# A change to a kernel

A Trainium2 kernel in Tile for eight cores. Each change is traced through the code before it is run; then its result is given, and at the end why.

## The inputs

From the reference program:

~~~python
D_MODEL = 1024
BATCH = 1
SEQ = 256
DEPTH = 2
ATT_HEADS = 8
ATT_KV_HEADS = 2
HEAD_DIM = 64
WINDOW = 128
ATT_BLOCK = 128
ATT_WIDTH = ATT_HEADS * HEAD_DIM
KV_WIDTH = ATT_KV_HEADS * HEAD_DIM
CONV_WIDTH = 512
CONV_K = 3
POOL_SIZES = (2, 4, 8, 16)
POOL_GROUP = 128
POOL_WIDTH = 512
SGU_GROUPS = 4
SGU_CHUNK = 128
SGU_WIDTH = 512
SGU_GROUP = SGU_WIDTH // SGU_GROUPS
N_BRANCH = 4
BRANCH_WIDTH = 512
IN_COLS = ATT_WIDTH + 2 * KV_WIDTH + 3 * CONV_WIDTH + POOL_WIDTH + 2 * SGU_WIDTH + N_BRANCH * D_MODEL
FFN_HIDDEN = 2816
N_EXPERTS = 8
TOP_K = 2
N_DENSE = (DEPTH + 1) // 2
N_MOE = DEPTH // 2
RMS_EPS = 1e-6
NEG_INF = -1e30
kernel_name = "hybrid_gated_multimixer_moe_trunk"
_drawn_inputs = setup_float32
def setup_float32(seed: int = 0) -> dict:
    key = jax.random.key(0)
    ks = jax.random.split(key, 24)
    nrm = lambda k, shape, scale: jax.random.normal(k, shape, jnp.float32) * scale
    gain = lambda k, shape: 1.0 + 0.05 * jax.random.normal(k, shape, jnp.float32)
    return {
        "x": nrm(ks[0], (BATCH, SEQ, D_MODEL), 1.0),
        "ln_mix_g": gain(ks[1], (DEPTH, D_MODEL)),
        "w_in": nrm(ks[2], (DEPTH, D_MODEL, IN_COLS), D_MODEL ** -0.5),
        "attn_sinks": nrm(ks[3], (DEPTH, ATT_HEADS), 1.0),
        "conv_w": nrm(ks[4], (DEPTH, CONV_K, CONV_WIDTH), CONV_K ** -0.5),
        "pool_w": nrm(ks[5], (DEPTH, len(POOL_SIZES), POOL_GROUP, POOL_GROUP), POOL_GROUP ** -0.5),
        "pool_scale": gain(ks[6], (DEPTH, POOL_WIDTH)),
        "sgu_w": nrm(ks[7], (DEPTH, SGU_GROUPS, SGU_CHUNK, SGU_CHUNK), SGU_CHUNK ** -0.5),
        "sgu_b": gain(ks[8], (DEPTH, SGU_GROUPS, SGU_CHUNK)),
        "w_branch": nrm(ks[9], (DEPTH, N_BRANCH, BRANCH_WIDTH, D_MODEL), BRANCH_WIDTH ** -0.5),
        "w_out": nrm(ks[10], (DEPTH, D_MODEL, D_MODEL), D_MODEL ** -0.5),
        "ln_ffn_g": gain(ks[11], (DEPTH, D_MODEL)),
        "dense_w_gate": nrm(ks[12], (N_DENSE, D_MODEL, FFN_HIDDEN), D_MODEL ** -0.5),
        "dense_w_up": nrm(ks[13], (N_DENSE, D_MODEL, FFN_HIDDEN), D_MODEL ** -0.5),
        "dense_w_down": nrm(ks[14], (N_DENSE, FFN_HIDDEN, D_MODEL), FFN_HIDDEN ** -0.5),
        "router_w": nrm(ks[15], (N_MOE, D_MODEL, N_EXPERTS), D_MODEL ** -0.5),
        "router_b": nrm(ks[16], (N_MOE, N_EXPERTS), 0.01),
        "moe_w_gate": nrm(ks[17], (N_MOE, N_EXPERTS, D_MODEL, FFN_HIDDEN), D_MODEL ** -0.5),
        "moe_w_up": nrm(ks[18], (N_MOE, N_EXPERTS, D_MODEL, FFN_HIDDEN), D_MODEL ** -0.5),
        "moe_w_down": nrm(ks[19], (N_MOE, N_EXPERTS, FFN_HIDDEN, D_MODEL), FFN_HIDDEN ** -0.5),
        "ln_final_g": gain(ks[20], (D_MODEL,)),
    }
def setup_float32(seed=0):
    import zlib
    import numpy as np
    out = dict(_drawn_inputs(seed))
    spreads = {}
    factors = {'attn_sinks': 2.871, 'router_b': 6.418}
    for name, (base, spread) in spreads.items():
        noise = np.random.default_rng([zlib.crc32(name.encode()), seed]).standard_normal(out[name].shape)
        drawn = base * np.exp(spread * noise) if base else spread * noise
        out[name] = __import__('jax').numpy.asarray(drawn.astype(out[name].dtype))
    for name, factor in factors.items():
        out[name] = (out[name] * factor).astype(out[name].dtype)
    return out
def setup_inputs():
    return {k: jnp.asarray(v).astype(jnp.bfloat16) for k, v in setup_float32(0).items()}
~~~

## The kernel

This version passes the check below.

~~~python
import ml_dtypes
import numpy as np
import concourse.bass as bass
from concourse import mybir
F32 = mybir.dt.float32
BF = mybir.dt.bfloat16
ALU = mybir.AluOpType
ACTF = mybir.ActivationFunctionType
AX = mybir.AxisListType
D = 1024
S = 256
IN_COLS = 7936
COL_Q, COL_K, COL_V, COL_C, COL_P, COL_U, COL_SV, COL_G = 0, 512, 640, 768, 2304, 2816, 3328, 3840
FH = 352
EH = 2816
NHT = 22
CAP = 96
EPS = 1e-6
ALL = ("core_a", "core_b", "hbm")
PAIR = ("core_a", "core_b")
def input_shard_spec():
    return {
        "attn_sinks": (None, ALL),
        "conv_w": (None, None, ALL),
        "pool_w": (None, PAIR, None, "hbm"),
        "pool_scale": (None, ALL),
        "sgu_w": (None, PAIR, None, None),
        "sgu_b": (None, PAIR, None),
        "w_branch": (None, "hbm", None, PAIR),
        "w_out": (None, None, ALL),
        "ln_ffn_g": (None, ALL),
        "dense_w_gate": (None, None, ALL),
        "dense_w_up": (None, None, ALL),
        "dense_w_down": (None, ALL, None),
        "moe_w_gate": (None, ALL, None, None),
        "moe_w_up": (None, ALL, None, None),
        "moe_w_down": (None, ALL, None, None),
    }
def _tables():
    p = np.arange(128)[:, None]
    f = np.arange(128)[None, :]
    ident = (p == f).astype(np.float32)
    neg = -1e30
    m_prev = np.where(f > p, 0.0, neg)
    m_cur = np.where(f <= p, 0.0, neg)
    amask = np.concatenate([m_cur, m_prev, m_cur], axis=1)
    upper = (p <= f).astype(np.float32)
    strict = (p < f).astype(np.float32)
    tab = np.concatenate([ident, amask, upper, strict], axis=1)
    bands = []
    t = np.arange(256)[None, :]
    s = np.arange(256)[:, None]
    for w in (2, 4, 8, 16):
        cnt = np.minimum(t + 1, w)
        m = ((s <= t) & (s > t - w)) / cnt - (s == t)
        bands.append(np.concatenate([m[:128, :128], m[:128, 128:], m[128:, 128:]], axis=1))
    bands = np.concatenate(bands, axis=1)
    f32 = np.broadcast_to(np.arange(256)[None, :], (128, 256))
    sel = np.concatenate([np.broadcast_to(np.eye(8)[e][None, :], (128, 8)) for e in range(8)], axis=1)
    return (tab.astype(ml_dtypes.bfloat16), bands.astype(ml_dtypes.bfloat16),
            np.ascontiguousarray(f32, dtype=np.float32), np.ascontiguousarray(sel, dtype=np.float32))
def kernel(tc, ins, outs):
    nc = tc.nc
    out = outs[0]
    pe, dve, act, pool_e, sp = nc.tensor, nc.vector, nc.scalar, nc.gpsimd, nc.sync
    pid = sp.partition_id()
    tab_np, bands_np, f32_np, sel_np = _tables()
    tab_d = nc.inline_tensor(tab_np, name="tab_c")
    bands_d = nc.inline_tensor(bands_np, name="bands_c")
    f32_d = nc.inline_tensor(f32_np, name="f32_c")
    sel_d = nc.inline_tensor(sel_np, name="sel_c")
    import contextlib
    es = contextlib.ExitStack()
    ET = mybir.EngineType
    with es:
        cst = es.enter_context(tc.sbuf_pool(name="cst", bufs=1))
        exch = es.enter_context(tc.sbuf_pool(name="exch", bufs=1))
        wts = es.enter_context(tc.sbuf_pool(name="wts", bufs=1))
        wk = es.enter_context(tc.sbuf_pool(name="wk", bufs=1))
        wk2 = es.enter_context(tc.sbuf_pool(name="wk2", bufs=2))
        ps = es.enter_context(tc.psum_pool(name="ps", bufs=1))
        cnt = [0]
        def T(pool, shape, dt=BF, name=None, tag=None, **kw):
            cnt[0] += 1
            nm = f"{name}_{cnt[0]}"
            return pool.tile(shape, dt, name=nm, tag=tag or nm, **kw)
        def mm(dt=F32, shape=None):
            return T(ps, shape or [128, 512], dt, name="mm", tag="mm", bufs=4)
        def sm(dt=F32, shape=None):
            return T(ps, shape or [128, 512], dt, name="sm", tag="sm", bufs=2)
        r_br = T(exch, [128, 8, 256], name="r_br")
        r_mg = T(exch, [128, 2, 8, 256], name="r_mg")
        r_x = T(exch, [128, 8, 256], name="r_x")
        r_st = T(exch, [128, 8, 2], F32, name="r_st")
        r_a2a = T(exch, [128, 8, 256], name="r_a2a")
        r_y = r_mg[:].rearrange("p i r f -> p (i r f)")[:, 0:1024].rearrange("p (r f) -> p r f", r=8)
        r_f = r_br[:]
        AG = dict(repeat="R p f -> S p R f")
        A2A = dict(rearrange="R p S f -> S p R f")
        NSEM = 18
        cc = es.enter_context(tc.collective(replica_groups=[list(range(8))],
                                            shared_outs=[r_br[:], r_mg[:], r_x[:], r_st[:], r_a2a[:]], sems=NSEM))
        nsem = [0]
        es.enter_context(tc.manual_schedule(engines={ET.PE, ET.DVE, ET.Activation, ET.Pool, ET.SP}))
        def send(dst, src, kind):
            sem = cc.sems[nsem[0]]
            nsem[0] += 1
            n = cc.remote_dma_broadcast_einops(dst, src, remote_sem=sem, **kind)
            return sem, n, dst
        def land(tok):
            cc.wait_inc(tok[0], tok[1], acquire=[tok[2]])
        SYNC = mybir.DependencyInfo(mybir.DependencyClass.Sync, mybir.DependencyReason.DATA)
        def load(out_, in_, gate=None):
            i = sp.dma_start(out=out_, in_=in_)
            if gate is not None:
                tc.add_manual_dep(i.ins, gate.ins.name, SYNC, reason="load order")
        def mul(out_, a, b):
            return dve.tensor_tensor(out=out_, in0=a, in1=b, op=ALU.mult)
        XT = 45056 + 19 * 4096
        xin = T(wts, [128, 2, D], name="xin", offset=XT + 4096)
        for b in range(2):
            load(xin[:, b], ins["x"][0, b * 128:b * 128 + 128])
        tab = T(cst, [128, 768], name="tab")
        ident, amask, upper, strict = tab[:, 0:128], tab[:, 128:512], tab[:, 512:640], tab[:, 640:768]
        act.dma_start(out=tab[:], in_=tab_d[:, :])
        gmix = T(cst, [128, 8], name="gmix")
        act.dma_start(out=gmix[:], in_=ins["ln_mix_g"][0].rearrange("(k p) -> p k", p=128),
                      allow_slow_non_contiguous=True)
        ones = T(cst, [128, 128], name="ones")
        dve.memset(ones[:], 1.0)
        onesf = T(cst, [128, 128], F32, name="onesf")
        dve.memset(onesf[:], 1.0)
        identf = T(cst, [128, 128], F32, name="identf")
        W_FFN = 24 * 1024 + 512
        WGU = 22 * 2048
        class MixW:
            pass
        def proj_tiles(w):
            w.w1 = T(wts, [128, 8, 384], name="w1", offset=0)
            w.w2 = T(wts, [128, 8, 256], name="w2", offset=6144)
        def rest_tiles(w):
            w.w3 = T(wts, [128, 8, 2, 256], name="w3", offset=10240)
            w.wb = T(wts, [128, 8, 256], name="wb", offset=18432)
            w.wo = T(wts, [128, 8, 128], name="wo", offset=22528)
        queue = []
        def feed(n, gate=None):
            for _ in range(n):
                queue.pop(0)(gate)
        def load_proj(w, l):
            src = ins["w_in"][l].rearrange("(k p) c -> p k c", p=128)
            def cols(dst, off, n):
                queue.append(lambda gate: load(dst, src[:, :, bass.ds(off, n)], gate))
            cols(w.w1[:, :, 0:64], pid * 64 + COL_Q, 64)
            cols(w.w1[:, :, 128:192], (pid // 4) * 64 + COL_K, 64)
            cols(w.w1[:, :, 64:128], pid * 64 + COL_C, 64)
            cols(w.w1[:, :, 192:256], pid * 64 + (COL_C + 512), 64)
            cols(w.w2[:, :, 0:64], (pid // 4) * 64 + COL_V, 64)
            cols(w.w2[:, :, 64:192], (pid // 2) * 128 + COL_P, 128)
            cols(w.w2[:, :, 192:256], pid * 64 + COL_SV, 64)
            cols(w.w1[:, :, 320:384], pid * 64 + (COL_C + 1024), 64)
            cols(w.w1[:, :, 256:320], pid * 64 + COL_U, 64)
        def load_gates(w, l, j, gate=None):
            src = ins["w_in"][l].rearrange("(k p) c -> p k c", p=128)
            load(w.w3[:, :, j, :],
                 src[:, :, bass.ds((pid % 2) * 2048 + (pid // 2) * 256 + (COL_G + j * 1024), 256)], gate)
        def load_branch(w, l, j, gate=None):
            load(w.wb[64 * j:64 * j + 64], ins["w_branch"][l, j].rearrange("(r p) c -> p r c", p=64), gate)
        def load_out(w, l, gate=None):
            load(w.wo[:], ins["w_out"][l].rearrange("(k p) c -> p k c", p=128), gate)
        mw0 = MixW()
        proj_tiles(mw0)
        rest_tiles(mw0)
        load_proj(mw0, 0)
        feed(9)
        load_gates(mw0, 0, 0)
        load_gates(mw0, 0, 1)
        load_branch(mw0, 0, 0)
        load_branch(mw0, 0, 1)
        load_out(mw0, 0)
        ppid = pool_e.partition_id()
        snk = T(cst, [128, 2], name="snk")
        pool_e.dma_start(out=snk[:], in_=ins["attn_sinks"].rearrange("l h -> h l").broadcast_to([128, 2]),
                         allow_slow_non_contiguous=True)
        convw = T(cst, [128, 2, 3], name="convw")
        pool_e.dma_start(out=convw[64:128], in_=ins["conv_w"].rearrange("l j c -> c l j"),
                         allow_slow_non_contiguous=True)
        sgw = T(cst, [128, 2, 128], name="sgw")
        pool_e.dma_start(out=sgw[:], in_=ins["sgu_w"].rearrange("l g t s -> t (l g) s"))
        sgb = T(cst, [1, 2, 128], name="sgb")
        pool_e.dma_start(out=sgb[:], in_=ins["sgu_b"].rearrange("l g t -> g l t"))
        bands = T(cst, [128, 384], name="bands")
        pool_e.dma_start(out=bands[:], in_=bands_d[:, bass.ds((ppid // 2) * 384, 384)])
        plw = T(cst, [128, 2, 64], name="plw")
        pool_e.dma_start(out=plw[:], in_=ins["pool_w"].rearrange("l g c d -> c (l g) d"))
        pls = T(cst, [64, 2], name="pls")
        pool_e.dma_start(out=pls[:], in_=ins["pool_scale"].rearrange("l c -> c l"), allow_slow_non_contiguous=True)
        xown = T(cst, [128, 2, 128], name="xown")
        gow = T(cst, [128, 4], name="gow")
        sel = T(cst, [128, 8], F32, name="sel")
        rw = T(cst, [128, 8, 8], name="rw")
        rb = T(cst, [128, 8], name="rb")
        gfin = T(cst, [128, 128], name="gfin")
        iota = T(cst, [128, 256], F32, name="iota")
        def late_params(gate):
            load(xown[:], ins["x"][0].rearrange("(b p) d -> p b d", p=128)[:, :, bass.ds(pid * 128, 128)], gate)
            sp.dma_start(out=gow[:, 0:2], in_=ins["ln_ffn_g"].rearrange("l p -> p l"), allow_slow_non_contiguous=True)
            sp.dma_start(out=gow[:, 2:3], in_=ins["ln_mix_g"][1:2].rearrange("l p -> p l")[bass.ds(pid * 128, 128)],
                         allow_slow_non_contiguous=True)
        def router_params(gate):
            load(sel[:], sel_d[:, bass.ds(pid * 8, 8)], gate)
            load(rw[:], ins["router_w"][0].rearrange("(k p) e -> p k e", p=128), gate)
            load(rb[:], ins["router_b"].broadcast_to([128, 8]), gate)
            load(gfin[:], ins["ln_final_g"][None, :][:, bass.ds(pid * 128, 128)].broadcast_to([128, 128]), gate)
            load(iota[:], f32_d[:, :], gate)
        late_params(None)
        negid = T(cst, [128, 128], name="negid")
        iotm = T(cst, [128, 256], F32, name="iotm")
        mhalf = T(cst, [128, 2], F32, name="mhalf")
        pool_e.memset(mhalf[:], -0.5)
        zpad = T(cst, [128, 258], name="zpad")
        pool_e.memset(zpad[:], 0.0)
        scrap = T(ps, [128, 512], F32, name="scrap", tag="scrap")
        def warm(n, after=None):
            for _ in range(n):
                pe.matmul(scrap[:], lhsT=ident, rhs=tab[:, 128:640], start=True, stop=True)
        gmixf = T(cst, [128, 8], F32, name="gmixf")
        dve.tensor_copy(gmixf[:], gmix[:])
        dve.tensor_copy(identf[:], ident)
        ssq = T(cst, [128, 2], F32, name="ssq")
        x0g = T(wts, [128, 8, 256], name="x0g", offset=XT + 8192)
        for b in range(2):
            junk = T(wts, [128, D], name="junk", offset=XT + b * 2048)
            act.activation(junk[:], xin[:, b], ACTF.Square, accum_out=ssq[:, b:b + 1])
        for k in range(0, 8, 2):
            tp = mm(BF, [128, 1024])
            for kk in range(2):
                for b in range(2):
                    pe.transpose(tp[:, kk * 256 + b * 128:kk * 256 + b * 128 + 128],
                                 xin[:, b, (k + kk) * 128:(k + kk + 1) * 128], ident)
            for kk in range(2):
                if kk:
                    act.activation(x0g[:, k + kk], tp[:, kk * 256:kk * 256 + 256], ACTF.Copy,
                                   scale=gmixf[:, k + kk:k + kk + 1])
                else:
                    dve.tensor_scalar(out=x0g[:, k + kk], in0=tp[:, kk * 256:kk * 256 + 256],
                                      scalar1=gmixf[:, k + kk:k + kk + 1], scalar2=None, op0=ALU.mult)
        def make_rstd(ssq_ap, out_=None):
            r = out_ if out_ is not None else T(wk2, [128, 2], F32, name="rstd", tag="rstd")
            dve.tensor_scalar(out=r[:], in0=ssq_ap, scalar1=1.0 / D, scalar2=EPS, op0=ALU.mult, op1=ALU.add)
            pool_e.tensor_tensor(out=r[:], in0=r[:], in1=mhalf[:], op=ALU.pow)
            return r
        def make_rbc(r):
            p = sm()
            for b in range(2):
                dgr = T(wk2, [128, 128], F32, name="dgr", tag="dgr")
                dve.tensor_scalar(out=dgr[:], in0=identf, scalar1=r[:, b:b + 1], scalar2=None, op0=ALU.mult)
                pe.matmul(p[:, b * 128:b * 128 + 128], lhsT=onesf, rhs=dgr[:], start=True, stop=True)
            bc = T(wk2, [128, 256], F32, name="rbc", tag="rbc")
            act.copy(bc[:], p[:, 0:256])
            return bc
        def ssq_landed():
            s_ = T(wk2, [128, 2], F32, name="ssx", tag="ssx")
            dve.tensor_reduce(out=s_[:], in_=r_st[:].rearrange("p r b -> p b r"), axis=AX.X, op=ALU.add)
            return s_
        xres = T(cst, [128, 256], F32, name="xres")
        xresg = T(cst, [128, 256], F32, name="xresg")
        gowf = T(cst, [128, 4], F32, name="gowf")
        hgow = T(cst, [128, 4], F32, name="hgow")
        snkn = T(cst, [128, 2], F32, name="snkn")
        snkf = T(cst, [128, 2], F32, name="snkf")
        plsf = T(cst, [64, 2], F32, name="plsf")
        rbf = T(cst, [128, 8], F32, name="rbf")
        cvf = T(cst, [128, 2, 3], F32, name="cvf")
        diag = []
        wsT = []
        def softmax_consts():
            dve.tensor_copy(snkf[:], snk[:])
            dve.tensor_scalar(out=snkn[:], in0=snk[:], scalar1=-1.0, scalar2=None, op0=ALU.mult)
            dve.tensor_copy(cvf[64:128], convw[64:128])
            for l in range(2):
                dg = T(cst, [128, 3, 64], name="cdiag")
                for j in range(3):
                    pool_e.tensor_scalar(out=dg[64:128, j], in0=tab[64:128, 64:128], scalar1=cvf[64:128, l, j:j + 1],
                                         scalar2=None, op0=ALU.mult)
                diag.append(dg)
        def sgu_consts():
            tp_ = sm(BF, [128, 1024])
            for l in range(2):
                pe.transpose(tp_[:, l * 128:128 + l * 128], sgw[:, l], ident)
            for l in range(2):
                w = T(cst, [128, 128], name="wsT")
                mul(w[:], tp_[:, l * 128:128 + l * 128], upper)
                wsT.append(w)
            dve.tensor_copy(plsf[:], pls[:])
        def residual_consts():
            tp_ = sm(BF, [128, 1024])
            for b in range(2):
                pe.transpose(tp_[:, b * 128:b * 128 + 128], xown[:, b], ident)
            dve.tensor_copy(gowf[:, 0:3], gow[:, 0:3])
            dve.tensor_scalar(out=hgow[:, 0:3], in0=gow[:, 0:3], scalar1=0.5, scalar2=None, op0=ALU.mult)
            dve.tensor_copy(xres[:], tp_[:, 0:256])
            dve.tensor_scalar(out=xresg[:], in0=xres[:], scalar1=gowf[:, 0:1], scalar2=None, op0=ALU.mult)
        def router_consts():
            dve.tensor_copy(rbf[:], rb[:])
            dve.tensor_scalar(out=negid[:], in0=ident, scalar1=-1024.0, scalar2=None, op0=ALU.mult)
            dve.tensor_scalar(out=iotm[:], in0=iota[:], scalar1=-1024.0, scalar2=None, op0=ALU.add)
        def send_stats(sqsrc):
            sq = T(wk, [128, 256], name="sq", tag="sq")
            act.activation(sq[:], sqsrc, ACTF.Square)
            p = sm()
            for b in range(2):
                pe.matmul(p[:, b:b + 1], lhsT=sq[:, b * 128:b * 128 + 128], rhs=ones[:, 0:1], start=True, stop=True)
            st = T(wk, [128, 2], F32, name="st", tag="st")
            gate = dve.tensor_copy(st[:], p[:, 0:2])
            return send(r_st[:], st[:], AG), gate
        def mixer(l, xg, tok, w, first_consts, loads):
            def proj(i):
                p = mm()
                for k in range(8):
                    pe.matmul(p[:, 0:256], lhsT=w.w1[:, k, i * 128:i * 128 + 128], rhs=xg[:, k, :],
                              start=(k == 0), stop=(k == 7))
                return p
            def vproj(b):
                p = mm()
                for k in range(8):
                    pe.matmul(p[:, 0:256], lhsT=xg[:, k, b * 128:b * 128 + 128], rhs=w.w2[:, k, :],
                              start=(k == 0), stop=(k == 7))
                return p
            if tok is None:
                rstd = make_rstd(ssq[:])
                warm(8)
                rbc = make_rbc(rstd)
                softmax_consts()
                p1 = proj(0)
                p2 = proj(1)
            else:
                land(tok[0])
                land(tok[1])
                rstd = make_rstd(ssq_landed()[:])
                p1 = proj(0)
                p2 = proj(1)
                rbc = make_rbc(rstd)
            t1 = T(wk, [128, 256], name="t1", tag="t31")
            t2 = T(wk, [128, 256], name="t2", tag="t32")
            t3 = T(wk, [128, 256], name="t3", tag="t33")
            vps = T(wk, [128, 2, 256], name="vps", tag="vps")
            ybr = T(wk, [128, 4, 2, 256], name="ybr", tag="ybr")
            th = T(wk, [128, 2, 2, 256], name="th", tag="ys")
            gall = T(wk, [128, 2, 2, 256], F32, name="gall", tag="hn")
            mall = T(wk, [128, 2, 2, 256], F32, name="mall", tag="pwT")
            def gates(j):
                p = mm()
                for i in range(2):
                    for k in range(8):
                        pe.matmul(p[:, i * 256:i * 256 + 256], lhsT=w.w3[:, k, j, i * 128:i * 128 + 128],
                                  rhs=xg[:, k, :], start=(k == 0), stop=(k == 7))
                g = gall[:, j]
                for i in range(2):
                    mul(g[:, i], p[:, i * 256:i * 256 + 256], rbc[:])
                act.activation(th[:, j], g, ACTF.Tanh, scale=0.5)
            mul(t1[:], p1[:, 0:256], rbc[:])
            mul(t2[:], p2[:, 0:256], rbc[:])
            pv0 = vproj(0)
            sc = sm()
            pe.matmul(sc[:, 0:384], lhsT=ident, rhs=amask, start=True, stop=False)
            pe.matmul(sc[:, 0:128], lhsT=t1[0:64, 0:128], rhs=t2[0:64, 0:128], start=False, stop=False)
            pe.matmul(sc[:, 128:384], lhsT=t1[0:64, 128:256], rhs=t2[0:64, 0:256], start=False, stop=True)
            act.activation(vps[:, 0], pv0[:, 0:256], ACTF.Copy, scale=rstd[:, 0:1])
            mx = T(wk2, [128, 2], F32, name="mx", tag="mx")
            dve.reduce_max(out=mx[:, 0:1], in_=sc[:, 0:128], axis=AX.X)
            dve.reduce_max(out=mx[:, 1:2], in_=sc[:, 128:384], axis=AX.X)
            nm = T(wk2, [128, 2], F32, name="nm", tag="nm")
            dve.tensor_scalar(out=nm[:], in0=mx[:], scalar1=-0.125, scalar2=snkn[:, l:l + 1], op0=ALU.mult, op1=ALU.min)
            pr = T(wk, [128, 384], name="pr", tag="pr")
            sums = T(wk2, [128, 2], F32, name="sums", tag="sums")
            se = T(wk2, [128, 2], F32, name="se", tag="se")
            act.activation(pr[:, 0:128], sc[:, 0:128], ACTF.Exp, bias=nm[:, 0:1], scale=0.125, accum_out=sums[:, 0:1])
            act.activation(pr[:, 128:384], sc[:, 128:384], ACTF.Exp, bias=nm[:, 1:2], scale=0.125,
                           accum_out=sums[:, 1:2])
            act.activation(se[:], nm[:], ACTF.Exp, bias=snkf[:, l:l + 1], scale=1.0)
            if tok is None:
                sgu_consts()
            p3 = proj(2)
            mul(t3[:], p3[:, 0:256], rbc[:])
            pool_e.tensor_tensor(out=zpad[64:128, 2:258], in0=t2[64:128], in1=t3[64:128], op=ALU.mult)
            pv1 = vproj(1)
            dve.tensor_tensor(out=sums[:], in0=sums[:], in1=se[:], op=ALU.add)
            dve.reciprocal(out=sums[:], in_=sums[:])
            prn = T(wk, [128, 384], name="prn", tag="prn")
            dve.tensor_scalar(out=prn[:, 0:128], in0=pr[:, 0:128], scalar1=sums[:, 0:1], scalar2=None, op0=ALU.mult)
            dve.tensor_scalar(out=prn[:, 128:384], in0=pr[:, 128:384], scalar1=sums[:, 1:2], scalar2=None,
                              op0=ALU.mult)
            act.activation(vps[:, 1], pv1[:, 0:256], ACTF.Copy, scale=rstd[:, 1:2])
            pp = mm()
            pe.matmul(pp[:, 0:128], lhsT=vps[:, 0, 64:192], rhs=bands[:, 0:128], start=True, stop=True)
            pe.matmul(pp[:, 128:256], lhsT=vps[:, 0, 64:192], rhs=bands[:, 128:256], start=True, stop=False)
            pe.matmul(pp[:, 128:256], lhsT=vps[:, 1, 64:192], rhs=bands[:, 256:384], start=False, stop=True)
            pl = T(wk, [128, 256], name="pl", tag="pl")
            act.copy(pl[:], pp[:, 0:256])
            sg = mm()
            for b in range(2):
                pe.matmul(sg[0:64, b * 128:b * 128 + 128], lhsT=vps[:, b, 192:256], rhs=wsT[l][:], start=True,
                          stop=False)
                pe.matmul(sg[0:64, b * 128:b * 128 + 128], lhsT=ones[0:1, 0:64], rhs=sgb[0:1, l], start=False,
                          stop=True)
            tpp = sm(BF, [128, 1024])
            for i in range(3):
                pe.transpose(tpp[:, i * 128:i * 128 + 128], prn[:, i * 128:i * 128 + 128], ident)
            pT = T(wk, [128, 384], name="pT", tag="pT")
            dve.tensor_copy(pT[:], tpp[:, 0:384])
            cp = mm()
            for j in range(3):
                pe.matmul(cp[64:128, 0:256], lhsT=diag[l][64:128, j], rhs=zpad[64:128, j:j + 256],
                          start=(j == 0), stop=(j == 2))
            pq = mm()
            pe.matmul(pq[0:64, 0:256], lhsT=plw[:, l], rhs=pl[:], start=True, stop=True)
            o = sm()
            pe.matmul(o[0:64, 0:128], lhsT=vps[:, 0, 0:64], rhs=pT[:, 0:128], start=True, stop=True)
            pe.matmul(o[0:64, 128:256], lhsT=vps[:, 0, 0:64], rhs=pT[:, 128:256], start=True, stop=False)
            pe.matmul(o[0:64, 128:256], lhsT=vps[:, 1, 0:64], rhs=pT[:, 256:384], start=False, stop=True)
            mul(ybr[64:128, 0, 1], sg[0:64, 0:256], t3[0:64])
            mul(ybr[64:128, 0, 0], cp[64:128, 0:256], t1[64:128])
            act.activation(ybr[0:64, 0, 1], pq[0:64, 0:256], ACTF.Copy, scale=plsf[:, l:l + 1])
            pool_e.tensor_copy(ybr[64:128, 1:4].rearrange("p s n t -> p s (n t)"),
                               ybr[64:128, 0:1].rearrange("p s n t -> p s (n t)").broadcast_to([64, 3, 512]))
            act.copy(ybr[0:64, 0, 0], o[0:64, 0:256])
            last = dve.tensor_copy(ybr[0:64, 1:4].rearrange("p s n t -> p s (n t)"),
                                   ybr[0:64, 0:1].rearrange("p s n t -> p s (n t)").broadcast_to([64, 3, 512]))
            tm = []
            tb = send(r_br[:], ybr[:].rearrange("p s n t -> p (s n) t"), A2A)
            if l == 0:
                proj_tiles(mw1)
                load_proj(mw1, 1)
            feed(loads[0], last)
            for j in range(2):
                gates(j)
            if tok is None:
                residual_consts()
            land(tb)
            for i in range(2):
                ups = [mm(), mm()]
                for r in range(8):
                    for j in range(2):
                        pe.matmul(ups[j][:, 0:256],
                                  lhsT=w.wb[64 * j:64 * j + 64, r, i * 128:i * 128 + 128],
                                  rhs=r_br[64 * j:64 * j + 64, r], start=(r == 0), stop=(r == 7))
                ms = mall[:, i]
                for j in range(2):
                    dve.scalar_tensor_tensor(out=ms[:, j], in0=th[:, j, i], scalar=1.0, in1=ups[j][:, 0:256],
                                             op0=ALU.add, op1=ALU.mult)
                mg = T(wk2, [128, 256], name="mg", tag="mg")
                last = dve.tensor_tensor(out=mg[:], in0=ms[:, 0], in1=ms[:, 1], op=ALU.add)
                tm.append(send(r_mg[:, i], mg[:], AG))
            warm(5)
            feed(loads[1], last)
            p = mm()
            for i in range(2):
                land(tm[i])
                for r in range(8):
                    pe.matmul(p[:, 0:256], lhsT=w.wo[:, 2 * (r // 2) + i], rhs=r_mg[:, i, r],
                              start=(i == 0 and r == 0), stop=(i == 1 and r == 7))
            return p
        def new_x(src, gcol, nextg):
            xs = T(wk, [128, 256], name="xs", tag="xs")
            dve.scalar_tensor_tensor(out=xs[:], in0=src, scalar=hgow[:, gcol:gcol + 1], in1=xresg[:],
                                            op0=ALU.mult, op1=ALU.add)
            tx = send(r_x[:], xs[:], AG)
            dve.scalar_tensor_tensor(out=xres[:], in0=src, scalar=0.5, in1=xres[:], op0=ALU.mult, op1=ALU.add)
            ts, gate = send_stats(xres[:])
            if nextg is not None:
                dve.tensor_scalar(out=xresg[:], in0=xres[:], scalar1=gowf[:, nextg:nextg + 1], scalar2=None,
                                  op0=ALU.mult)
            return xs, tx, ts, gate
        wfg = T(wts, [128, 8, FH], name="wfg", offset=W_FFN)
        wfu = T(wts, [128, 8, FH], name="wfu", offset=W_FFN + 5632)
        wfd = T(wts, [128, 3, D], name="wfd", offset=W_FFN + 11264)
        queue.append(lambda g: load(wfg[:], ins["dense_w_gate"][0].rearrange("(k p) c -> p k c", p=128), g))
        queue.append(lambda g: load(wfu[:], ins["dense_w_up"][0].rearrange("(k p) c -> p k c", p=128), g))
        queue.append(lambda g: load(wfd[:, 0:2], ins["dense_w_down"][0, 0:256].rearrange("(k p) c -> p k c", p=128), g))
        queue.append(lambda g: load(wfd[0:96, 2], ins["dense_w_down"][0, 256:352], g))
        feed(1)
        ORDER = [6, 7, 8, 9, 10, 0, 1, 2, 3, 4, 5]
        wgu, wdn = {}, {}
        def load_gu(c, q):
            t = T(wts, [128, 8, 256], name="wgu", offset=WGU + (c * 2 + q) * 4096)
            wgu[c, q] = t
            src = ins[("moe_w_gate", "moe_w_up")[q]][0, 0].rearrange("(k p) c -> p k c", p=128)
            queue.append(lambda g: load(t[:], src[:, :, c * 256:c * 256 + 256], g))
        def load_dn(c):
            t = T(wts, [128, 2, D], name="wdn", offset=c * 4096)
            wdn[c] = t
            src = ins["moe_w_down"][0, 0, c * 256:c * 256 + 256].rearrange("(k p) c -> p k c", p=128)
            queue.append(lambda g: load(t[:], src, g))
        mw1 = MixW()
        p = mixer(0, x0g, None, mw0, True, (2, 3))
        xs, tx, ts, gate = new_x(p[:, 0:256], 0, 2)
        rest_tiles(mw1)
        feed(7, gate)
        router_params(gate)
        for c in (6, 7):
            for q in range(2):
                load_gu(c, q)
        feed(3, gate)
        land(tx)
        land(ts)
        rstd = make_rstd(ssq_landed()[:])
        act_t = []
        rbc = None
        dacc = [T(ps, [128, 512], F32, name="dacc", tag="y0"), scrap, None, None]
        def ffn_down(h):
            n = 128 if h < 2 else 96
            for j in range(8):
                pe.matmul(dacc[j // 2][:, (j % 2) * 256:(j % 2) * 256 + 256],
                          lhsT=wfd[0:n, h, j * 128:j * 128 + 128], rhs=act_t[h][0:n], start=(h == 0 and j % 2 == 0),
                          stop=(h == 2 and j % 2 == 1))
        for h in range(3):
            n = 128 if h < 2 else 96
            pgu = mm()
            pg, pu = pgu[0:n, 0:256], pgu[0:n, 256:512]
            for dst, wf in ((pg, wfg), (pu, wfu)):
                for k in range(8):
                    pe.matmul(dst, lhsT=wf[:, k, h * 128:h * 128 + n], rhs=r_x[:, k], start=(k == 0), stop=(k == 7))
            if rbc is None:
                rbc = make_rbc(rstd)
            gs = T(wk2, [128, 256], F32, name="gs", tag="gs")
            mul(gs[0:n], pg, rbc[0:n])
            tt = T(wk2, [128, 256], F32, name="tt", tag="mt")
            act.activation(tt[0:n], gs[0:n], ACTF.Tanh, scale=0.5)
            us = T(wk2, [128, 256], F32, name="us", tag="g")
            mul(us[0:n], pu, rbc[0:n])
            dve.scalar_tensor_tensor(out=tt[0:n], in0=tt[0:n], scalar=1.0, in1=gs[0:n], op0=ALU.add, op1=ALU.mult)
            a = T(wk, [128, 256], name="a", tag=f"act{h}")
            mul(a[0:n], tt[0:n], us[0:n])
            act_t.append(a)
        dacc[2:4] = [sm(), sm()]
        for h in range(3):
            ffn_down(h)
        snd = T(wts, [128, 8, 256], name="snd", offset=XT + 4096)
        for j in range(4):
            d_ = snd[:, 2 * j:2 * j + 2].rearrange("p j t -> p (j t)")
            if j % 2:
                gate = act.copy(d_, dacc[j][:])
            else:
                dve.tensor_copy(d_, dacc[j][:])
        ta = send(r_a2a[:], snd[:], A2A)
        warm(5)
        load_gates(mw1, 1, 0, gate)
        land(ta)
        p = mm()
        for r in range(8):
            pe.matmul(p[:, 0:256], lhsT=ident, rhs=r_a2a[:, r], start=(r == 0), stop=(r == 7))
        warm(5)
        xs, tx, ts, gate = new_x(p[:, 0:256], 2, 1)
        load_gates(mw1, 1, 1, gate)
        load_branch(mw1, 1, 0, gate)
        load_branch(mw1, 1, 1, gate)
        load_out(mw1, 1, gate)
        for c in (8, 9, 10):
            for q in range(2):
                load_gu(c, q)
        feed(4, gate)
        router_consts()
        p = mixer(1, r_x, (tx, ts), mw1, False, (2, 1))
        xs, tx, ts, gate = new_x(p[:, 0:256], 1, None)
        load_dn(6)
        load_dn(7)
        for q in range(2):
            load_gu(0, q)
        load_dn(8)
        load_dn(9)
        for c in (1, 2):
            for q in range(2):
                load_gu(c, q)
        load_dn(10)
        load_dn(0)
        for c in (3, 4):
            for q in range(2):
                load_gu(c, q)
        load_dn(1)
        load_dn(2)
        for q in range(2):
            load_gu(5, q)
        for c in (3, 4, 5):
            load_dn(c)
        feed(len(queue), gate)
        xrt = T(wk, [128, 2, 128], F32, name="xrt")
        tpx = sm()
        for b in range(2):
            pe.transpose(tpx[:, b * 128:b * 128 + 128], xres[:, b * 128:b * 128 + 128], identf)
        dve.tensor_copy(xrt[:].rearrange("p b d -> p (b d)"), tpx[:, 0:256])
        land(tx)
        lgp = sm()
        for b in range(2):
            for k in range(8):
                pe.matmul(lgp[:, b * 8:b * 8 + 8], lhsT=r_x[:, k, b * 128:b * 128 + 128], rhs=rw[:, k],
                          start=(k == 0), stop=(k == 7))
        land(ts)
        rstd = T(wk, [128, 2], F32, name="rstdm")
        make_rstd(ssq_landed()[:], rstd)
        hn = T(wk, [128, 2, 8, 128], name="hn")
        for b in range(2):
            tp_ = mm(BF, [128, 1024])
            for k in range(8):
                pe.transpose(tp_[:, k * 128:k * 128 + 128], r_x[:, k, b * 128:b * 128 + 128], ident)
            act.activation(hn[:, b].rearrange("p k d -> p (k d)"), tp_[:], ACTF.Copy, scale=rstd[:, b:b + 1])
        lg = T(wk, [128, 2, 8], F32, name="lg")
        m8 = T(wk, [128, 2, 8], F32, name="m8")
        ix = T(wk, [128, 2, 8], mybir.dt.uint32, name="ix")
        ixf = T(wk, [128, 2, 2], F32, name="ixf")
        msk = T(wk, [128, 2, 8], name="msk")
        oh = T(wk, [128, 2, 8], F32, name="oh")
        cmb = T(wk, [128, 2, 8], F32, name="cmb")
        for b in range(2):
            dve.scalar_tensor_tensor(out=lg[:, b], in0=lgp[:, b * 8:b * 8 + 8], scalar=rstd[:, b:b + 1], in1=rbf[:],
                                     op0=ALU.mult, op1=ALU.add)
        for b in range(2):
            dve.max(out=m8[:, b], in_=lg[:, b])
        for b in range(2):
            dve.max_index(out=ix[:, b], in_max=m8[:, b], in_values=lg[:, b])
        dve.tensor_copy(ixf[:], ix[:, :, 0:2])
        for b in range(2):
            dve.tensor_scalar(out=oh[:, b], in0=iota[:, 0:8], scalar1=ixf[:, b, 0:1], scalar2=None, op0=ALU.is_equal)
        for b in range(2):
            dve.scalar_tensor_tensor(out=msk[:, b], in0=iota[:, 0:8], scalar=ixf[:, b, 1:2], in1=oh[:, b],
                                     op0=ALU.is_equal, op1=ALU.add)
        pos = sm()
        pe.matmul(pos[:, 0:8], lhsT=negid[:], rhs=msk[:, 0], start=True, stop=False)
        pe.matmul(pos[:, 0:8], lhsT=strict, rhs=msk[:, 0], start=False, stop=True)
        pe.matmul(pos[:, 8:16], lhsT=ones[:], rhs=msk[:, 0], start=True, stop=False)
        pe.matmul(pos[:, 8:16], lhsT=negid[:], rhs=msk[:, 1], start=False, stop=False)
        pe.matmul(pos[:, 8:16], lhsT=strict, rhs=msk[:, 1], start=False, stop=True)
        pe.matmul(pos[:, 16:24], lhsT=ones[:], rhs=msk[:, 0], start=True, stop=False)
        pe.matmul(pos[:, 16:24], lhsT=ones[:], rhs=msk[:, 1], start=False, stop=True)
        posw = T(wk, [128, 2, 8], F32, name="posw")
        po = T(wk, [128, 2], F32, name="po")
        for b in range(2):
            dve.scalar_tensor_tensor(out=posw[:, b], in0=pos[:, b * 8:b * 8 + 8], scalar=1.0, in1=sel[:], op0=ALU.mult,
                                     op1=ALU.mult, accum_out=po[:, b:b + 1])
        posm = T(wk, [128, 2, 8], F32, name="posm")
        pb0 = T(wk, [128, 2, CAP], name="pb", tag="pb")
        hg0 = T(wk, [128, 8, CAP], name="hg", tag="hg")
        pwT = T(wk, [128, 2, 8, 128], name="pwT", tag="pwT")
        pws = T(wk, [128, 2, 8, CAP], name="pws", tag="ybr")
        def pick(c0, n, pb):
            for b in range(2):
                dve.tensor_scalar(out=pb[:, b, 0:n], in0=iotm[:, c0:c0 + n], scalar1=po[:, b:b + 1], scalar2=None,
                                  op0=ALU.is_equal)
        def gather_rows(n, pb, hg):
            for k0 in (0, 4):
                q = mm()
                for k in range(4):
                    for b in range(2):
                        pe.matmul(q[:, k * n:k * n + n], lhsT=hn[:, b, k0 + k], rhs=pb[:, b, 0:n], start=(b == 0),
                                  stop=(b == 1))
                dst = hg[:, k0:k0 + 4, 0:n]
                if k0:
                    act.copy(dst, q[:, 0:4 * n].rearrange("p (k n) -> p k n", k=4))
                else:
                    dve.tensor_copy(dst, q[:, 0:4 * n].rearrange("p (k n) -> p k n", k=4))
        def combine_weights():
            dve.tensor_copy(posm[:].rearrange("p b e -> p (b e)"), pos[:, 0:16])
            dm = T(wk, [128, 2], F32, name="dm")
            dve.tensor_tensor(out=dm[:], in0=m8[:, :, 1], in1=m8[:, :, 0], op=ALU.subtract)
            ew = T(wk, [128, 2], F32, name="ew")
            act.activation(ew[:], dm[:], ACTF.Exp)
            w1t = T(wk, [128, 2], F32, name="w1t")
            dve.tensor_scalar(out=w1t[:], in0=ew[:], scalar1=2.0, scalar2=2.0, op0=ALU.mult, op1=ALU.add)
            dve.reciprocal(out=w1t[:], in_=w1t[:])
            mul(ew[:], ew[:], w1t[:])
            for b in range(2):
                dve.tensor_scalar(out=oh[:, b], in0=iota[:, 0:8], scalar1=ixf[:, b, 0:1], scalar2=w1t[:, b:b + 1],
                                  op0=ALU.is_equal, op1=ALU.mult)
                dve.tensor_scalar(out=cmb[:, b], in0=iota[:, 0:8], scalar1=ixf[:, b, 1:2], scalar2=ew[:, b:b + 1],
                                  op0=ALU.is_equal, op1=ALU.mult)
            dve.tensor_tensor(out=cmb[:], in0=cmb[:], in1=oh[:], op=ALU.add)
        def moe_pass(c0, n, hg, ry):
            it = iotm[:, c0:c0 + n]
            y0 = T(ps, [128, 512], F32, name="y0", tag="y0")
            y1 = scrap
            groups = [ORDER[i:i + 2] for i in range(0, 11, 2)]
            def scatter_weights(b):
                for e in range(8):
                    dve.tensor_scalar(out=pws[:, b, e, 0:n], in0=it, scalar1=posm[:, b, e:e + 1],
                                      scalar2=cmb[:, b, e:e + 1], op0=ALU.is_equal, op1=ALU.mult)
            def scatter_t(b):
                tq = sm(BF, [128, 1024])
                for e in range(8):
                    pe.transpose(tq[0:n, e * 128:e * 128 + 128], pws[:, b, e, 0:n], ident)
                act.copy(pwT[0:n, b].rearrange("p e t -> p (e t)"), tq[0:n, :])
            pend = None
            nd = 0
            def down(hts, aa):
                nonlocal nd
                for i, (c, h) in enumerate(hts):
                    for y, o0 in ((y0, 0), (y1, 512)):
                        pe.matmul(y[0:n, :], lhsT=aa[:, i * n:i * n + n], rhs=wdn[c][:, h, o0:o0 + 512],
                                  start=(nd == 0), stop=(nd == NHT - 1))
                    nd += 1
            for gi, grp in enumerate(groups):
                hts = [(c, h) for c in grp for h in range(2)]
                pg, pu = mm(), mm()
                for dst, q in ((pg, 0), (pu, 1)):
                    for i, (c, h) in enumerate(hts):
                        for k in range(8):
                            pe.matmul(dst[:, i * n:i * n + n], lhsT=wgu[c, q][:, k, h * 128:h * 128 + 128],
                                      rhs=hg[:, k, 0:n], start=(k == 0), stop=(k == 7))
                if pend is not None:
                    down(*pend)
                m = len(hts) * n
                tg = T(wk2, [128, 4 * CAP], F32, name="mt", tag="mt")
                act.activation(tg[:, 0:m], pg[:, 0:m], ACTF.Tanh, scale=0.5)
                dve.scalar_tensor_tensor(out=tg[:, 0:m], in0=tg[:, 0:m], scalar=1.0, in1=pg[:, 0:m], op0=ALU.add,
                                         op1=ALU.mult)
                aa = T(wk2, [128, 4 * CAP], name="ma", tag="ma")
                mul(aa[:, 0:m], tg[:, 0:m], pu[:, 0:m])
                pend = (hts, aa)
                if gi in (1, 2):
                    scatter_weights(gi - 1)
                if gi in (2, 3):
                    scatter_t(gi - 2)
            down(*pend)
            ys = T(wk, [128, 8, 128], name="ys", tag="ys")
            act.copy(ys[0:n, 0:4].rearrange("p s d -> p (s d)"), y0[0:n, :])
            dve.tensor_copy(ys[0:n, 4:8].rearrange("p s d -> p (s d)"), y1[0:n, :])
            ty = send(ry[0:n], ys[0:n], A2A)
            land(ty)
            fo = sm()
            for b in range(2):
                for e in range(8):
                    pe.matmul(fo[:, b * 128:b * 128 + 128], lhsT=pwT[0:n, b, e], rhs=ry[0:n, e], start=(e == 0),
                              stop=(e == 7))
            dve.tensor_tensor(out=xrt[:].rearrange("p b d -> p (b d)"), in0=fo[:, 0:256],
                              in1=xrt[:].rearrange("p b d -> p (b d)"), op=ALU.add)
        cmax = T(wk, [128, 1], F32, name="cmax")
        cmaxi = T(wk, [128, 1], mybir.dt.int32, name="cmaxi")
        dve.reduce_max(out=cmax[:], in_=pos[:, 16:24], axis=AX.X)
        dve.tensor_copy(cmaxi[:], cmax[:])
        pick(0, CAP, pb0)
        gather_rows(CAP, pb0, hg0)
        combine_weights()
        cv = nc.values_load(cmaxi[0:1, 0:1])
        with tc.If(cv > CAP):
            for i, c0 in enumerate(range(CAP, S, CAP)):
                n = min(CAP, S - c0)
                pbx = T(wk, [128, 2, CAP], name="pbx", tag="pb")
                pick(c0, n, pbx)
                gather_rows(n, pbx, r_br)
                moe_pass(c0, n, r_br, r_a2a[:].rearrange("p r f -> p (r f)")[:, (i % 2) * 1024:(i % 2) * 1024 + 1024]
                         .rearrange("p (r f) -> p r f", r=8))
        moe_pass(0, CAP, hg0, r_y)
        fst = T(wk, [128, 2], F32, name="fst", tag="st")
        for b in range(2):
            jk = T(wk2, [128, 128], F32, name="jk", tag="g")
            act.activation(jk[:], xrt[:, b], ACTF.Square, accum_out=fst[:, b:b + 1])
        fs = T(wk, [128, 2, 128], name="fs")
        for b in range(2):
            mul(fs[:, b], xrt[:, b], gfin[:])
        ts = send(r_st[:], fst[:], AG)
        tx = send(r_f, fs[:].rearrange("p b d -> p (b d)"), AG)
        land(ts)
        fr = make_rstd(ssq_landed()[:])
        land(tx)
        for b in range(2):
            ob = T(wts, [128, D], name="ob", offset=45056 + b * 2048)
            dve.tensor_scalar(out=ob[:].rearrange("p (r d) -> p r d", r=8), in0=r_f[:, :, b * 128:b * 128 + 128],
                              scalar1=fr[:, b:b + 1], scalar2=None, op0=ALU.mult)
            sp.dma_start(out=out[0, b * 128:b * 128 + 128, :], in_=ob[:])
~~~

## The check

Each version is built for the chip and then run in the instruction-level simulator with its race detector on. The run must end, and the outputs must be finite and agree with the reference within bounds. A version can fail by a data race, a semaphore race, a deadlock, NaN or inf, wrong values, a read of memory that it has not written, or a refusal by the build. The simulator fills memory that was never written with NaN and refuses most reads of bytes that still belong to an earlier tile. Tile gives a tile its slot at its first write; tiles of one tag take their slots in the order in which the code first writes them, while other ready work may be reordered; a deadlock over slots is found when the kernel is built. The race detector takes semaphore waits and drains, with what follows from them, as order. Queue order serves between TensorE's matmuls and transposes, except in the row-tile case below; on another engine it does not order a compute instruction's write after an earlier compute instruction's read, whatever the distance. It also counts as data races, when nothing orders them, two engines on one PSUM bank and 32-partition quadrant, reads included; two matmuls from different row tiles of one tiling mode into one bank and quadrant; and two Pool instructions in which different Q7 cores both read or both write the same 16 partitions, the cores being counted from each operand's start partition. A wait on an engine's compute instruction covers its earlier compute instructions. Most reads of SBUF or PSUM bytes last written under another tensor's name are refused, padding included.

## Change 1, to the kernel above

~~~diff
--- before.py
+++ after.py
@@ -97,7 +97,7 @@
         r_f = r_br[:]
         AG = dict(repeat="R p f -> S p R f")
         A2A = dict(rearrange="R p S f -> S p R f")
-        NSEM = 18
+        NSEM = 20
         cc = es.enter_context(tc.collective(replica_groups=[list(range(8))],
                                             shared_outs=[r_br[:], r_mg[:], r_x[:], r_st[:], r_a2a[:]], sems=NSEM))
         nsem = [0]
@@ -738,6 +738,26 @@
         pick(0, CAP, pb0)
         gather_rows(CAP, pb0, hg0)
         combine_weights()
+        moe_pass(0, CAP, hg0, r_y)
+        def final_norm():
+            fst = T(wk, [128, 2], F32, name="fst", tag="st")
+            for b in range(2):
+                jk = T(wk2, [128, 128], F32, name="jk", tag="g")
+                act.activation(jk[:], xrt[:, b], ACTF.Square, accum_out=fst[:, b:b + 1])
+            fs = T(wk, [128, 2, 128], name="fs")
+            for b in range(2):
+                mul(fs[:, b], xrt[:, b], gfin[:])
+            ts = send(r_st[:], fst[:], AG)
+            tx = send(r_f, fs[:].rearrange("p b d -> p (b d)"), AG)
+            land(ts)
+            fr = make_rstd(ssq_landed()[:])
+            land(tx)
+            for b in range(2):
+                ob = r_mg[:, 1, 4 * b:4 * b + 4].rearrange("p r f -> p (r f)")
+                dve.tensor_scalar(out=ob.rearrange("p (r d) -> p r d", r=8), in0=r_f[:, :, b * 128:b * 128 + 128],
+                                  scalar1=fr[:, b:b + 1], scalar2=None, op0=ALU.mult)
+                sp.dma_start(out=out[0, b * 128:b * 128 + 128, :], in_=ob)
+        final_norm()
         cv = nc.values_load(cmaxi[0:1, 0:1])
         with tc.If(cv > CAP):
             for i, c0 in enumerate(range(CAP, S, CAP)):
@@ -747,21 +767,4 @@
                 gather_rows(n, pbx, r_br)
                 moe_pass(c0, n, r_br, r_a2a[:].rearrange("p r f -> p (r f)")[:, (i % 2) * 1024:(i % 2) * 1024 + 1024]
                          .rearrange("p (r f) -> p r f", r=8))
-        moe_pass(0, CAP, hg0, r_y)
-        fst = T(wk, [128, 2], F32, name="fst", tag="st")
-        for b in range(2):
-            jk = T(wk2, [128, 128], F32, name="jk", tag="g")
-            act.activation(jk[:], xrt[:, b], ACTF.Square, accum_out=fst[:, b:b + 1])
-        fs = T(wk, [128, 2, 128], name="fs")
-        for b in range(2):
-            mul(fs[:, b], xrt[:, b], gfin[:])
-        ts = send(r_st[:], fst[:], AG)
-        tx = send(r_f, fs[:].rearrange("p b d -> p (b d)"), AG)
-        land(ts)
-        fr = make_rstd(ssq_landed()[:])
-        land(tx)
-        for b in range(2):
-            ob = T(wts, [128, D], name="ob", offset=45056 + b * 2048)
-            dve.tensor_scalar(out=ob[:].rearrange("p (r d) -> p r d", r=8), in0=r_f[:, :, b * 128:b * 128 + 128],
-                              scalar1=fr[:, b:b + 1], scalar2=None, op0=ALU.mult)
-            sp.dma_start(out=out[0, b * 128:b * 128 + 128, :], in_=ob[:])
+            final_norm()
~~~

### Trace

1. The diff, hunk by hunk.
   - `NSEM = 18` becomes 20: collective semaphores.
   - `moe_pass(0, CAP, hg0, r_y)` moves ahead of `values_load` and the `If`. It touches `hg0`, `pws`, `pwT`, the `mm`/`sm`/`y0`/`scrap` banks, `xrt` and `r_y`.
   - The tail becomes `final_norm()`: tags `st`, `g`, `ssx`, `rstd`, a fresh `fs` per call, and `r_st`, `r_f` (which is `r_br`) and `out`. `ob` moves from `wts` offset 45056 to `r_mg[:, 1, 4*b:4*b+4]`.
   - It is called once before the `If` and once as the last statement inside it. The old tail after the `If` is removed.

2. Semaphore count. Each mixer sends `tb` and two `tm`: 3, twice, gives 6. Three `new_x` calls send two each: 12 in all. `ta` makes 13. `moe_pass(0)` makes 14 and the first `final_norm` 16. In the `If`, `range(96, 256, 96)` gives c0 = 96 and 192, so 18. The second `final_norm` takes indices 18 and 19. Twenty sends meet `sems=20`, and none is used twice. In an untaken branch indices 16 to 19 see neither send nor wait. `cmax` comes from column counts over all tokens, which every core computes from the same broadcast `r_x` and `r_st`, so the cores branch alike.

3. The bytes of `ob`. `r_mg` is [128, 2, 8, 256], so `[:, 1, 4b:4b+4]` holds 4 x 256 = 1024 bf16, equal to `D`. Flat columns are 2048..3071 for b=0 and 3072..4095 for b=1. `r_y` is flat columns 0..1023, so there is no overlap with pass 0's landing. The view splits as r=8, d=128, matching `r_f[:, :, b*128:b*128+128]`. VectorE reads and writes SBUF here, and SP reads SBUF: legal operands. The DMA reads bytes written by `dve.tensor_scalar` under the same tensor `r_mg`.

4. Could a remote write still arrive in `r_mg[:, 1]`? Its last remote writers are the `tm[1]` sends of mixer 1, closed by `land(tm[i])` with acquire on `r_mg[:, i]`. The local PE reads in the `w.wo` loop precede the VectorE write, and Tile tracks that tile pair. Overflow passes land in `r_a2a`, not `r_mg`. The access is ordered.

5. Why does the weight area matter? `WGU = 22 * 2048 = 45056`, so the old `ob` lay on `wgu[0, 0]`, which overflow passes read through `wgu[c, q]`. With the pass order reversed, those weights must survive the first `final_norm`. The move to `r_mg` leaves every `wgu` and `wdn` tile intact. `hn`, `po`, `posm`, `cmb`, `iotm` and `pwT` are also not replaced before the branch. `ybr` holds `pws` and is shared only with the mixer. `hg0` is no longer needed.

6. `r_br` is both the `r_f` landing and the overflow gather buffer. First call: peers write `r_f`; `land(tx)` waits for all eight senders; VectorE reads it into `ob`. Then `gather_rows(n, pbx, r_br)` writes locally: VectorE for k0=0, ScalarE for k0=4. ScalarE's write against VectorE's earlier read is a cross-engine WAR on one tile, which Tile semaphores. No peer can send into `r_br` again until its second `final_norm`.

7. Can a fast peer's second `tx` hit `r_br` while this core still multiplies from it? The peer must pass `land(ty)` for c0=192, which needs this core's `ys`. `ys` comes from `y0`/`y1`, whose matmuls depend on `aa`, computed from matmuls reading `r_br`. The last gate/up group feeds the last `down`, so all `hg` reads precede this `ty`. The write is ordered after the reads.

8. `r_st`: could the second `ts` overwrite values that `ssq_landed` of the first call still reads? That read is a VectorE reduce. Half of `ys` is a later `dve.tensor_copy`, and the send waits for it; a wait on an engine's compute instruction covers its earlier compute instructions. The peer lands that `ty` before its second send. The first call's `r_st` write is likewise after each peer's router-time reduce, through pass 0's `ty`.

9. `r_a2a` in the branch: i=0 uses flat columns 0..1023 and i=1 uses 1024..2047. Its earlier reader is the `ta` reduction on PE, before `new_x(p, 2, 1)`, whose sends every core has since landed. The halves are disjoint, so pass 192 cannot strike pass 96's data. Rows 0:64 are written and read for n=64.

10. `out` is written twice when the branch is taken. Are the two DMAs ordered? The Trainium skill's DMA page warns that two DMAs on one queue are not ordered. Here the second VectorE write of the same `ob` bytes must wait for the first DMA's read of them, by its completion semaphore, and that semaphore also means the first data landed in `out`. The second DMA waits for that VectorE write. For each b the same `out` rows use the same `ob`, so the order holds without any DRAM tracking.

11. Slots. `fst` tag `st` has one buffer: the second `fst` waits for the first send to finish reading, which waits on nothing later. `jk` in `g` rotates two buffers. `ssx` and `rstd` rotate too. PSUM stays 4 + 2 + 1 + 1 = 8 banks. `pos` in `sm` is last read in `combine_weights`, before pass 0's `scatter_t`. No cycle over slots appears.

12. Space grows by the second `fs`, 512 bytes, so a sum is needed, with 32-byte padding.
   - `wts`: 45056 + 22 x 4096 = 135168.
   - `exch`: 4096 + 8192 + 4096 + 64 + 4096 = 20544.
   - `cst`: 12480, being about 11200 up to `cvf`, 768 for `cdiag`, 512 for `wsT`.
   - `wk`: 30592 before, including both the `hn` tag and the separate `hn` tile; 31104 now.
   - `wk2`: 6592 x 2 = 13184.
   
   The total is 212480. The Trainium skill's SBUF page gives 224 - 16, about 208 KiB, that is 212992. It fits with a few hundred bytes left; this margin is thin, as the page says "≈".

13. Values. The first output normalises `xrt` with pass 0 only. When cv <= 96 that is complete, since `pick(0, CAP)` covers every position. When cv > 96, passes 96 and 192 add to `xrt` and the second `final_norm` recomputes `fst`, `fs` and `out`. `xrt` is fp32, and only the order of addition changes. `final_norm` does not alter `xrt`. ScalarE's reads of `xrt` and the later VectorE add are tracked.

14. `values_load(cmaxi[0:1, 0:1])` now comes after `final_norm`. `cmaxi` is a private tile written by `dve.tensor_copy` and never reused. The load still has its producer.

15. Weighing. No fault is certain. The riskiest new access is `ob` in `r_mg[:, 1]`, closed by `land(tm[i])` and the disjoint `r_y` columns; next is the second use of `r_br`, closed by `land(ty)`. The residual risks are the few hundred bytes of spare SBUF and the sends in the taken branch. The forecast is a pass.

Verdict before the run: it passes the check (chance of passing: 82 in 100).

### Result

The version passed the check.

## Why change 1 passed

A near version deadlocked:

~~~text
concourse.bass_interp.DeadlockException: Deadlock detected!
Tile ob_289_1669 (needed by I-1670, InstTensorScalarPtr from kernel.py::757) is waiting for a slot of tag 'ob_289' (without tag= or offset=, a tile's tag is its name) of pool 'wts' (bufs=1); live tiles on the bytes of that tag's free slots: wgu_203_985.
If tiles on the same bytes must be live at the same time, give one of them other bytes, for example with offset= or a larger ring window.
Core 0, ins I-1671, InstDMACopy from kernel.py::759 deadlocked waiting for instruction I-1670, InstTensorScalarPtr from kernel.py::757 to complete in instruction I-1671
[cut]
~~~

From that version to this one:

~~~diff
--- before.py
+++ after.py
@@ -754,8 +754,8 @@
             land(tx)
             for b in range(2):
-                ob = T(wts, [128, D], name="ob", offset=45056 + b * 2048)
-                dve.tensor_scalar(out=ob[:].rearrange("p (r d) -> p r d", r=8), in0=r_f[:, :, b * 128:b * 128 + 128],
+                ob = r_mg[:, 1, 4 * b:4 * b + 4].rearrange("p r f -> p (r f)")
+                dve.tensor_scalar(out=ob.rearrange("p (r d) -> p r d", r=8), in0=r_f[:, :, b * 128:b * 128 + 128],
                                   scalar1=fr[:, b:b + 1], scalar2=None, op0=ALU.mult)
-                sp.dma_start(out=out[0, b * 128:b * 128 + 128, :], in_=ob[:])
+                sp.dma_start(out=out[0, b * 128:b * 128 + 128, :], in_=ob)
         final_norm()
         cv = nc.values_load(cmaxi[0:1, 0:1])
~~~

The place where the change could most easily have broken is the output staging. `final_norm()` now runs before `tc.If(cv > CAP)`, while the overflow passes inside the branch still read the expert weights through `wgu[c, q]`.

Tile hands over bytes only when the tile living there is released, and a tile is released after its last accessor. The near version kept `ob = T(wts, [128, D], name="ob", offset=45056 + b * 2048)`. `WGU = 22 * 2048` is 45056, so those bytes are `wgu[0, 0]`, whose last readers are the matmuls in the branch. The branch comes after the first `final_norm()`. The message names this: `ob_289` of pool `wts` waits for a slot whose bytes hold the live `wgu_203_985`, and the output DMA I-1671 waits on I-1670.

The deciding rule is stated by the message and follows from the code's offsets. In the kernel before the change, `ob` had the same offset but came after the `If`, when the weights had no later reader.

The passing version writes `ob = r_mg[:, 1, 4 * b:4 * b + 4]`. That is part of an existing tile, so no slot is needed. Its last remote data, declared by `land(tm[i])` in mixer 1, was waited for by the `w.wo` matmuls that read it, and `r_y` covers only columns 0 to 1023, while `ob` covers 2048 to 4095.

On a chip. No chip run of this version is shown, and a pass in the simulator leaves that open.

The trace in hindsight. The forecast was right. Step 5 decided it: it found that 45056 is `wgu[0, 0]` and that overflow passes still need it. It spoke of weights that must "survive"; the message shows the actual failure is a slot wait, not an overwrite.

Step 2 is wrong that in an untaken branch indices 16 to 19 "see neither send nor wait": there is no send, but the join pads their counts up to the taken arm's, and the end of the kernel waits for every announced count.

Step 6 says "`land(tx)` waits for all eight senders"; `land` itself holds no engine, and later accesses of the acquired `r_f` wait. Step 7's "must pass `land(ty)`" and step 8's "lands that `ty`" err in the same way: the `fo` matmuls that read `ry` wait, and the second sends follow them through `xrt`, so the order still holds.

The result settles the doubt over space and that over semaphore count for the build. Whether the branch was taken is not shown, so what steps 7 to 10 say of it is not shown to have run.

To carry over. When work that takes a tile at a fixed pool offset moves ahead of a branch, check which tile owns those bytes and whether the branch still reads it, since the new tile waits for that release.
